# A change to a kernel

A Trainium2 kernel in raw Bass. Each change is traced through the code before it is run; then its result is given, and at the end why.

## The inputs

From the reference program:

~~~python
D_MODEL = 1024
BATCH = 1
SEQ = 512
DEPTH = 1
DEC_BATCH = 8
DEC_SEQ = 8
PAST_LEN = 4096
PAGE_SIZE = 128
D_MIX = D_MODEL
D_A = D_MIX // 2
D_B = D_MIX - D_A
DH_A = 128
H_A = D_A // DH_A
DH_B = 64
H_B = D_B // DH_B
CONV_W = 4
CHUNK = 64
R_DECAY = 64
R_AAA = 64
R_GATE = 128
D_A_IN = 4 * D_A + 2 * H_A
D_B_IN = 3 * D_B + R_DECAY + R_AAA + R_GATE
D_IN = D_A_IN + D_B_IN
N_EXPERTS = 16
N_GROUPS = 4
EXPERTS_PER_GROUP = N_EXPERTS // N_GROUPS
TOP_K = 2
D_EXP = 512
ALPHA = (2 * DEPTH) ** 0.25
BETA = (8 * DEPTH) ** -0.25
LN_EPS = 1e-5
GN_EPS_A = 1e-6
GN_EPS_B = 64e-5
kernel_name = 'hybrid_mlstm_rwkv7_moe_step'
_drawn_inputs = setup_inputs
def setup_inputs(seed: int = 0) -> dict:
    key = jax.random.key(seed)
    ks = iter(jax.random.split(key, 48))
    f32 = jnp.float32
    nrm = lambda shape, s=1.0: jax.random.normal(next(ks), shape, f32) * s
    return {
        'x_prompt': nrm((BATCH, SEQ, D_MODEL)),
        'x_sample': nrm((DEC_BATCH, DEC_SEQ, D_MODEL)),
        'state_mlstm_C': nrm((DEPTH, DEC_BATCH, H_A, DH_A, DH_A), 0.1),
        'state_mlstm_n': nrm((DEPTH, DEC_BATCH, H_A, DH_A), 0.1),
        'state_mlstm_m': nrm((DEPTH, DEC_BATCH, H_A)),
        'state_mlstm_conv': nrm((DEPTH, DEC_BATCH, CONV_W - 1, 2 * D_A)),
        'state_rwkv_S': nrm((DEPTH, DEC_BATCH, H_B, DH_B, DH_B), 0.1),
        'state_rwkv_shift': nrm((DEPTH, DEC_BATCH, D_B_IN)),
        'ln0_g': 1.0 + nrm((D_MODEL,), 0.02),
        'ln0_b': nrm((D_MODEL,), 0.02),
        'w_in': nrm((DEPTH, D_MODEL, D_IN), D_MODEL ** -0.5),
        'conv_w': nrm((DEPTH, CONV_W, 2 * D_A), CONV_W ** -0.5),
        'conv_b': nrm((DEPTH, 2 * D_A), 0.02),
        'b_i': nrm((DEPTH, H_A), 0.1),
        'b_f': 3.0 + nrm((DEPTH, H_A), 0.5),
        'gn_a_g': 1.0 + nrm((DEPTH, D_A), 0.02),
        'mu_shift': jax.random.uniform(next(ks), (DEPTH, D_B_IN), f32),
        'w0': jax.random.uniform(next(ks), (DEPTH, D_B), f32, minval=-4.0, maxval=0.0),
        'w2': nrm((DEPTH, R_DECAY, D_B), 0.5 * R_DECAY ** -0.5),
        'a0': nrm((DEPTH, D_B), 0.1),
        'a2': nrm((DEPTH, R_AAA, D_B), 0.5 * R_AAA ** -0.5),
        'g2': nrm((DEPTH, R_GATE, D_B), R_GATE ** -0.5),
        'k_k': 1.0 + nrm((DEPTH, D_B), 0.1),
        'k_a': 1.0 + nrm((DEPTH, D_B), 0.1),
        'r_k': nrm((DEPTH, H_B, DH_B), 0.1),
        'lnx_g': 1.0 + nrm((DEPTH, D_B), 0.02),
        'lnx_b': nrm((DEPTH, D_B), 0.02),
        'w_out': nrm((DEPTH, D_MIX, D_MODEL), BETA * D_MIX ** -0.5),
        'ln1_g': 1.0 + nrm((DEPTH, D_MODEL), 0.02),
        'ln1_b': nrm((DEPTH, D_MODEL), 0.02),
        'w_router': nrm((D_MODEL, N_EXPERTS), D_MODEL ** -0.5),
        'b_router': nrm((N_EXPERTS,), 0.01),
        'we_gate': nrm((DEPTH, N_EXPERTS, D_MODEL, D_EXP), D_MODEL ** -0.5),
        'we_up': nrm((DEPTH, N_EXPERTS, D_MODEL, D_EXP), D_MODEL ** -0.5),
        'we_down': nrm((DEPTH, N_EXPERTS, D_EXP, D_MODEL), BETA * D_EXP ** -0.5),
        'ln2_g': 1.0 + nrm((DEPTH, D_MODEL), 0.02),
        'ln2_b': nrm((DEPTH, D_MODEL), 0.02),
    }
def setup_inputs(seed=0):
    import zlib
    import numpy as np
    out = dict(_drawn_inputs(seed))
    spreads = {}
    factors = {'gn_a_g': 5.922, 'lnx_g': 8.0, 'lnx_b': 16.962, 'ln2_g': 8.645, 'ln2_b': 7.896}
    for name, (base, spread) in spreads.items():
        noise = np.random.default_rng([zlib.crc32(name.encode()), seed]).standard_normal(out[name].shape)
        drawn = base * np.exp(spread * noise) if base else spread * noise
        out[name] = jnp.asarray(drawn.astype(out[name].dtype))
    for name, factor in factors.items():
        out[name] = (out[name] * factor).astype(out[name].dtype)
    return out
~~~

## The kernel

This version passes the check below. Parts that the changes do not touch are left out, as marked.

~~~python
from contextlib import ExitStack
import math
import numpy as np
import concourse.bass as bass
import concourse.mybir as mybir
from concourse.alu_op_type import AluOpType as ALU
F32 = mybir.dt.float32
BF16 = mybir.dt.bfloat16
U32 = mybir.dt.uint32
ACT = mybir.ActivationFunctionType
AX = mybir.AxisListType
D, SEQ, NB, LS = 1024, 512, 8, 8
NS = NB * LS
N = SEQ + NS
TILES = SEQ // 128 + 1
PT = TILES - 1
KD = D // 128
DA, DB = 512, 512
HA, DHA = 4, 128
# ... lines 20 to 30 left out
def rows(i):
    return 128 if i < PT else NS
def cols(i):
    return slice(128 * i, 128 * i + rows(i))
def build(nc, dr, stage=9):
    with ExitStack() as ctx:
        def sem(name):
            return ctx.enter_context(nc.semaphore(name))
        arena = ctx.enter_context(nc.sbuf_tensor("arena", [128, 53200], F32))
        banks = ctx.enter_context(nc.psum_tensor("banks", [128, 4096], F32))
        bank = [banks[:, 512 * i:512 * i + 512] for i in range(8)]
        HALF = N // 2
        PAIR0 = 512 - HALF
        def pair(n):
            at = 1024 * (n % 2) + PAIR0
# ... lines 46 to 61 left out
        keep = Region(0, KEEP)
        ident = keep(128)
# ... lines 64 to 70 left out
        sel = keep(HA, 128)
        headsel = keep(2)
        seqmask = keep(NB)
        NPRM = 74
        prmc = keep(NPRM)
# ... lines 76 to 79 left out
        gn_a, lnx_g, lnx_b = keep(DA), keep(DB), keep(DB)
        hg = keep(TILES, D)
# ... lines 82 to 88 left out
        S = keep(NJ, 128)
# ... lines 90 to 95 left out
        woldb = keep(HA, 12)
        colg = keep(3, TILES, HA)
# ... lines 98 to 102 left out
        outs = keep(5, 128)
        mv = keep(TILES, 2)
        st6 = keep(2, 6)
# ... lines 106 to 111 stand in the diff
        x = hg
        ln_rows, ln_cols = outs[0:16, 0, :], outs[:, 1, 0:16]
        t1 = Region(KEEP, T1)
        raw = [t1(604) for _ in range(2)]
        t1_after_raw = t1.at
# ... lines 117 to 121 left out
        shrows, cvrows, nrows = g(14, 128), g(8, 128), g(128)
        g = Region(t1_after_raw + N + DB + 585 + 14 * 128, T1)
        LI, LF, bb, mm, d0, d1, wsr, emt, ta_, tb_ = (g(N) for _ in range(10))
        m0r, mprev, blast, mlast, wold = g(8), g(12), g(12), g(12), g(12)
        gbias, gw = keep(2), g(KD, 64)
        assert g.at <= KEEP + T1
# ... lines 128 to 139 left out
        xwm = c.at
# ... lines 141 to 158 left out
        xT = t2(KD, N)
# ... lines 160 to 188 left out
        ones, before = (keep(64).bitcast(BF16) for _ in range(2))
# ... lines 190 to 204 left out
        for at in (KEEP + T1, arr_off(arr)):
# ... lines 206 to 220 left out
        q_ = Sems()
# ... lines 222 to 230 left out
        def wcol(n):
# ... lines 232 to 234 left out
            if n < 22 and what in (MV, MO):
                return (2 + what // MO) * DA + 128 * j
            if n < 22:
                return DA_IN + DB * (R_, K_, V_).index(what) + 128 * j
            return DA * ((n - 22) % 2) + 128 * ((n - 22) // 2)
# ... lines 240 to 252 left out
        def Q(c):
            return slice(32 * c, 32 * c + 32)
        LOW, HIGH = slice(0, 64), slice(64, 128)
        PAIRS = ((0, Q(0), Q(1)), (1, Q(2), Q(3)))
        def hooks(i, l):
            return ("Z", "U", "O", "G")[l] if i else None
        MU, CWR, CBR, KKR, KAR, W0R, A0R, RKR = 0, 14, 46, 54, 58, 62, 66, 70
# ... lines 260 to 265 left out
        def sa(ap):
            return ap[:, SEQ:N].rearrange("p (b t) -> p b t", b=NB)
        def wide(ap, n):
# ... lines 269 to 274 stand in the diff
                if i == 0:
                    for v, name in ((0, "ln0_g"), (1, "ln0_b")):
                        sp.dma_start(ln_rows[8 * v:8 * v + 8], flat(dr[name], KD)).then_inc(x_loaded[1], 16)
            for n in range(SLOTS):
                if n >= NW:
# ... lines 280 to 285 stand in the diff
                        sp.dma_start(dr["x_kept"][128 * i:128 * i + rows(i), :], x[0:rows(i), i, :]).then_inc(q_["x_kept"], 16)
                if n == 1:
                    for ap, name in ((ln_g, "ln0_g"), (ln_b, "ln0_b")):
# ... lines 289 to 292 left out
                    for ap, name, w in ((gn_a, "gn_a_g", DA), (lnx_g, "lnx_g", DB), (lnx_b, "lnx_b", DB)):
                        sp.dma_start(ap, brow(dr[name][0], w)).then_inc(q_["gn_loaded"], 16)
            stored = 0
            def store(dst, src, **kw):
                nonlocal stored
                stored += 1
                sp.dma_start(dst, src, **kw).then_inc(q_["stored"], 16)
# ... lines 300 to 308 left out
            store(dr["p_m"][0].rearrange("b h -> h b"), mrow[0:HA, 3:4], allow_slow_non_contiguous=True)
            store(dr["s_m"][0].rearrange("b h -> h b"), mrow[0:HA, 4:12], allow_slow_non_contiguous=True)
# ... lines 311 to 321 left out
            for h in range(HB):
                sp.wait_ge(q_["ss_read"], h + 1)
                store(dr["s_S"][0, :, h].rearrange("b v k -> v b k"), Sld[64 * (h % 2):64 * (h % 2) + 64, h // 2, :, :])
                if h == HB - 1:
                    sp.wait_ge(q_["ss_projected"], HB)
                    sp.wait_ge(q_["x_kept"], 16 * TILES)
                    for i in range(TILES):
                        sp.dma_start(xln[0:rows(i), i, :], dr["x_kept"][128 * i:128 * i + rows(i), :]).then_inc(q_["x_back"], 16)
            sp.wait_ge(q_["stored"], 16 * stored)
            sp.wait_ge(q_["hb_done"], TILES)
            for ap, src, w in ((l1g, dr["ln1_g"][0], D), (l1b, dr["ln1_b"][0], D), (l2g, dr["ln2_g"][0], D), (l2b, dr["ln2_b"][0], D), (brr, dr["b_router"], NE)):
                sp.dma_start(ap, brow(src, w)).then_inc(q_["x_back"], 16)
# ... lines 334 to 338 left out
            def expert_w(e_, p_):
                wgu, wd = wexp[p_]
                for g_, name in enumerate(("we_gate", "we_up")):
                    sp.dma_start(wgu[:, g_], dr[name][0, bass.ds(e_, 1)].rearrange("a (p k) c -> p (a k) c", k=KD)).then_inc(wgu_loaded[p_], 16)
# ... lines 343 to 375 left out
        def _(pool):
            step = [0]
            def link(ins):
                step[0] += 1
                ins.then_inc(q_["pool_step"], 1)
                pool.wait_ge(q_["pool_step"], step[0])
# ... lines 382 to 386 left out
            pool.nop().then_inc(q_["consts_made"], 1)
# ... lines 388 to 434 left out
            pool.nop().then_inc(q_["consts_made"], 1)
# ... lines 436 to 455 left out
            pool.memset(vext[:, :, :, 128:129], 1.0).then_inc(q_["consts_made"], 1)
# ... lines 457 to 464 left out
            pool.memset(qpad, 0.0).then_inc(q_["consts_made"], 1)
# ... lines 466 to 530 left out
            link(pool.tensor_tensor(ident2, ident[:, 0:64], ident[:, 64:128], ALU.add))
# ... lines 532 to 559 left out
        def _(act):
            step = [0]
            def link(ins):
# ... lines 563 to 581 stand in the diff
                for k in range(4):
                    v = bank[2 * (i % 2)][:, 128 * k:128 * k + rows(i)]
                    ins = act.activation(xT[:, k, cols(i)], v, ACT.Identity, bias=ln_cols[:, 8 + k:9 + k], scale=ln_cols[:, k:k + 1])
                ins.then_inc(q_["xt_ready"], 1)
            for i in range(TILES):
                n = rows(i)
# ... lines 588 to 597 stand in the diff
                act.wait_ge(q_["slot_projected"], n + 1)
                if k >= 2:
                    act.wait_ge(q_["raw_used"], k - 1)
                    act.wait_ge(q_["raw_collected"], k - 1)
                elif k == 0:
                    act.wait_ge(q_["consts_made"], 2)
                    act.wait_ge(q_["ln0_steps"], 3)
                rw, both_ = raw[k % 2], pair(n)
                A, B = both_[:, 0:SEQ], both_[:, SEQ:N]
                if n < 22:
                    sv = rw[:, 513:585].rearrange("p (b t) -> p b t", b=NB)
                    act.copy(sv[:, :, 0], shiftc[:, shift_tile(n), :])
                    act.copy(rw[:, 1:513], A)
                    act.copy(sv[:, :, 1:9], B.rearrange("p (b t) -> p b t", b=NB)).then_inc(q_["slot_read"], 1)
                else:
                    sv = rw[:, 515:603].rearrange("p (b t) -> p b t", b=NB)
                    c = 4 * ((n - 22) % 2) + (n - 22) // 2
                    if k < 16:
                        act.copy(rw[:, 0:3], resets[:, 0:SEQ:128][:, 0:3])
                    act.copy(sv[:, :, 0:3], convc[:, c, :].rearrange("p (b w) -> p b w", b=NB))
                    act.copy(rw[:, 3:515], A)
                    act.copy(sv[:, :, 3:11], B.rearrange("p (b t) -> p b t", b=NB)).then_inc(q_["slot_read"], 1)
            act.wait_ge(q_["gate_steps"], 1)
            act.activation(ta_[0:HA, :], ta_[0:HA, :], ACT.Exp).then_inc(q_["gate_exps"], 1)
            act.wait_ge(q_["gate_steps"], 2)
            act.activation(tb_[0:HA, :], ta_[0:HA, :], ACT.Ln).then_inc(q_["gate_exps"], 1)
            to_raw(0)
            act.wait_ge(q_["gate_steps"], 3)
            act.activation(wint[0:HA, :], wint[0:HA, :], ACT.Exp)
            act.activation(wsr[0:HA, :], wsr[0:HA, :], ACT.Exp)
# ... lines 628 to 641 stand in the diff
                act.activation(E2, L, ACT.Exp)
                act.activation(E3, L, ACT.Exp, scale=-1.0)
                act.activation(em[:, j, :], lmid[:, j, :], ACT.Exp).then_inc(q_["decays"], 1)
            def post(j):
                act.wait_ge(q_["post_projected"], j + 1)
                act.copy(bon[:, 0:PT, 2 * j:2 * j + 2], bank[7][:, 0:8].rearrange("p (i h) -> p i h", h=2))
                act.copy(bon[0:NS, PT, 2 * j:2 * j + 2], bank[7][0:NS, 8:10])
                act.copy(vtok[:, 0:PT, 128 * j:128 * j + 128], bank[6].rearrange("p (i f) -> p i f", i=PT))
                act.copy(vtok[0:NS, PT, 128 * j:128 * j + 128], bank[7][0:NS, 128:256]).then_inc(q_["post_read"], 1)
            def to_heads(j, what):
# ... lines 652 to 654 left out
                if what == MV:
                    act.copy(vext[:, 0:PT, j, 0:128], A)
                    act.copy(vext[0:NS, PT, j, 0:128], B).then_inc(q_["slot_read"], 1)
                else:
                    if j == 0:
                        act.wait_ge(q_["x_kept"], 16 * TILES)
                    act.activation(hg[:, 0:PT, 128 * j:128 * j + 128], A, ACT.Tanh, scale=0.5)
# ... lines 662 to 667 stand in the diff
                    post(j - 1)
                to_raw(slot_of(j, V_))
                act.wait_ge(q_["lora_projected"], j + 1)
                if j:
                    act.wait_ge(q_["rwkv_made"], j)
                for dst, A, B, hb in ((ld, bank[4], bank[5][:, 0:NS], HW0), (a_, bank[6], bank[7][:, 256:256 + NS], HA0)):
                    act.activation(dst[:, 0:SEQ], A[:, :], ACT.Tanh, bias=dprm[:, hb + j:hb + j + 1], scale=0.5)
                    ins = act.activation(dst[:, SEQ:N], B, ACT.Tanh, bias=dprm[:, hb + j:hb + j + 1], scale=0.5)
# ... lines 676 to 679 left out
                act.activation(nrm[:, 0:SEQ], bank[4][:, :], ACT.Sqrt)
                act.activation(nrm[:, SEQ:N], bank[5][:, 0:NS], ACT.Sqrt).then_inc(q_["norms"], 1)
            def silu_tanh(k):
                act.wait_ge(q_["raw_used"], 15 + k)
                act.activation(th, zc, ACT.Tanh, scale=0.5).then_inc(q_["silu_tanh"], 1)
            def head_std(h):
                act.wait_ge(q_["ha_moments"], h + 1)
                act.activation(rstd, mv[:, :, 1], ACT.Sqrt).then_inc(q_["ha_std"], 1)
            def unit(h):
# ... lines 689 to 691 left out
                for i in range(TILES):
                    n = rows(i)
                    src = bank[6][:, 128 * i:128 * i + 128] if i < PT else bank[7][0:NS, 0:128]
                    ins = act.activation(kw[0:n, i, :], src, ACT.Copy, scale=colg[0:n, 1, i, h:h + 1])
# ... lines 696 to 701 left out
                for i in range(TILES):
                    n = rows(i)
                    src = bank[6][:, 128 * i:128 * i + 128] if i < PT else bank[7][0:NS, 128:192]
                    ins = act.activation(dm[0:n, i, 0:n], src, ACT.Exp, bias=colg[0:n, 0, i, h:h + 1])
# ... lines 706 to 714 left out
                act.copy(hh[0:NS, PT, :], bank[5][0:NS, 129:258]).then_inc(q_["num_read"], 1)
# ... lines 716 to 735 left out
            def recur(i, what):
# ... lines 737 to 739 left out
                if what == "Z":
                    act.wait_ge(q_["z_projected"], i + 1)
                    act.copy(Zs[0:n], bank[6][0:n, :]).then_inc(q_["z_read"], 1)
                if what == "O":
                    act.wait_ge(q_["o_projected"], i + 1)
                    act.copy(hg[0:n, i, DA:D], bank[6 if i < PT else 4][0:n, :]).then_inc(q_["o_read"], 1)
                if what == "G":
                    act.wait_ge(q_["hb_moments"], i + 1)
                    act.activation(sqs[0:n], sqs[0:n], ACT.Sqrt, scale=1.0 / DHB).then_inc(q_["hb_std"], 1)
            def gate_copy(i):
# ... lines 750 to 752 left out
                act.copy(gate_b[0:rows(i)], bank[7][0:rows(i), :]).then_inc(q_["gate_read"], 1)
            def h_copy(i):
                n = rows(i)
                at = (6, 6, 0)[i] if i < 3 else 4
# ... lines 757 to 763 left out
            for i in range(TILES):
# ... lines 765 to 774 left out
                if i < PT:
# ... lines 776 to 781 left out
                    act.copy(X64[i % 2][Q(1), :, Q(0)], bank[2][Q(1), 0:256].rearrange("p (h s) -> p h s", h=HB)).then_inc(q_["inverse_copied"], 1)
                    recur(i - 1, hooks(i, 2))
                    act.wait_ge(q_["inverse_projected"], 4 * i + 3)
                    act.copy(W64[HIGH], bank[4][HIGH, :].rearrange("p (h s) -> p h s", h=HB)).then_inc(q_["inverse_copied"], 1)
# ... lines 786 to 790 left out
                for l in range(LV):
                    for q in range(2):
                        if l:
                            act.wait_ge(q_["w_projected"], ix(l, q) + 1)
                            act.copy(W[q][0:n, :, 0:n], bank[q][0:n, :].rearrange("p (h t) -> p h t", h=4)[:, :, 0:n]).then_inc(q_["w_read"], 1)
# ... lines 796 to 798 left out
            for j in range(NJ):
# ... lines 800 to 802 left out
                act.copy(SsT[64:128, j], bank[2 * (j % 2) + 1][64:128, :].rearrange("p (b v) -> p b v", b=NB)).then_inc(q_["st_read"], 1)
            act.wait_ge(q_["sample_turned"], 3)
            act.copy(zt, bank[6].rearrange("p (j v t) -> p j v t", j=NJ, v=2)).then_inc(q_["exps_done"], 1)
# ... lines 806 to 810 left out
            def row_std(stat, n):
                act.wait_ge(q_["ln_moments"], TILES + stat)
                act.activation(rstd[0:n, 0:1], mv[0:n, 0, 1:2], ACT.Sqrt).then_inc(q_["ln_std"], 1)
# ... lines 814 to 842 left out
            def expert(it, p_, last=False):
                e_ = 2 * it + p_
                A, B = bank[2 * p_], bank[2 * p_ + 1]
                for hf, (dst, src) in enumerate(((hsl[:, NARROW], B[:, 0:128]), (hsl[:, WIDE], A[:, 0:256]))):
                    act.wait_ge(q_["hidden"], 2 * e_ + hf + 1)
                    act.wait_ge(q_["hid_ready"], 2 * e_ + hf + 1)
                    act.activation(dst, src, ACT.Silu).then_inc(q_["hid_silu"], 1)
# ... lines 850 to 854 left out
                act.copy(ysb[:, 512:768], bank[5][:, 0:256]).then_inc(q_["y_slots_ready"], 1)
# ... lines 856 to 859 left out
                for r in range(4):
                    act.dma_start(slots[64:96, 256 * r:256 * r + 256], ysb[Q(r), 512:768]).then_inc(q_["y_stored"], 16)
# ... lines 862 to 867 left out
            with act.If(over):
                act.wait_ge(q_["combined"], TILES)
                for i in range(TILES):
                    n = rows(i)
                    act.wait_ge(q_["all_turned"], i + 1)
                    for q in range(2):
                        v = bank[6 + q].rearrange("p (a b) -> p a b", a=4)[:, :, 0:n]
                        ins = act.copy(dxT[:, 4 * q:4 * q + 4, cols(i)], v)
# ... lines 876 to 882 left out
            for i in range(TILES):
                n = rows(i)
                act.wait_ge(q_["ln_moments"], 2 * TILES + i + 1)
                act.activation(rstd[0:n, i:i + 1], mv[0:n, i, 1:2], ACT.Sqrt).then_inc(q_["ln_std"], 1)
        @block.vector
        def _(dve):
            step = [0]
            def link(ins):
                step[0] += 1
                ins.then_inc(q_["dve_step"], 1)
                dve.wait_ge(q_["dve_step"], step[0])
# ... lines 894 to 900 stand in the diff
                n = rows(i)
                for q in range(2):
                    ins = dve.bn_stats(out=st2[0:n, q, :], in_=x[0:n, i, 512 * q:512 * q + 512])
                link(ins)
                link(dve.bn_aggr(out=mv[0:n, i, :], in_=st2[0:n]))
                dve.tensor_scalar(mv[0:n, i, 1:2], mv[0:n, i, 1:2], 1e-5, None, ALU.add).then_inc(q_["ln_moments"], 1)
            def x_scales(i):
                n = rows(i)
                dve.wait_ge(q_["ln_std"], i + 1)
# ... lines 910 to 915 stand in the diff
                    ins = dve.tensor_scalar(xT[:, k, cols(i)], v, ln_cols[:, k:k + 1], ln_cols[:, 8 + k:9 + k], ALU.mult, ALU.add)
                ins.then_inc(q_["xt_high"], 1)
            def x_kept(i):
                n = rows(i)
                xi = x[0:n, i, :]
                dve.wait_ge(q_["ln0_loaded"], 32)
                dve.wait_ge(q_["x_turned"], i + 2)
# ... lines 923 to 940 stand in the diff
            dve.tensor_copy(convc, bank[4][:, 186:378].rearrange("p (a b) -> p a b", a=8))
            dve.tensor_copy(ncol, bank[4][:, 378:410]).then_inc(q_["ln0_steps"], 1)
            dve.wait_ge(q_["ln0_steps"], 3)
            dve.tensor_scalar(dprm[:, HW0:HW0 + 4], prmc[:, W0R:W0R + 4], 0.5, None, ALU.mult)
            dve.tensor_scalar(dprm[:, HA0:HA0 + 4], prmc[:, A0R:A0R + 4], 0.5, None, ALU.mult)
            link(dve.tensor_scalar(dprm[:, OMKA:OMKA + 4], prmc[:, KAR:KAR + 4], -1.0, 1.0, ALU.mult, ALU.add))
            def shift(n, dst):
                dve.wait_ge(q_["slot_read"], n + 1)
                k = raw_of(n)
                rw, m = raw[k % 2], P(MU + shift_tile(n))
# ... lines 951 to 955 left out
                dve.wait_ge(q_["raw_used"], k + 1)
            def gate_rows():
# ... lines 958 to 967 stand in the diff
                dve.tensor_scalar(ta_[R], ta_[R], 1.0, None, ALU.add).then_inc(q_["gate_steps"], 1)
                dve.wait_ge(q_["gate_exps"], 2)
                link(dve.scalar_tensor_tensor(out=LF[R], in0=LF[R], scalar=0.0, in1=tb_[R], op0=ALU.min, op1=ALU.subtract))
                dve.wait_ge(q_["consts_made"], 2)
                dve.tensor_tensor_scan(bb[R], resets[R], LF[R], 0.0, ALU.mult, ALU.add)
                dve.tensor_copy(d0[R], LF[R])
                dve.tensor_copy(d1[R], LI[R])
                link(dve.tensor_tensor(mprev[R, 4:12], LF[R, SEQ:N:LS], m0r[R], ALU.add))
                link(dve.tensor_tensor(d1[R, SEQ:N:LS], mprev[R, 4:12], LI[R, SEQ:N:LS], ALU.max))
                link(dve.memset(d0[R, SEQ:N:LS], NEG))
                link(dve.tensor_tensor_scan(mm[R], d0[R], d1[R], 0.0, ALU.add, ALU.max))
                dve.memset(mprev[R, 0:1], 0.0)
                dve.tensor_copy(mprev[R, 1:4], mm[R, 127:384:128])
                dve.tensor_copy(mprev[R, 4:12], m0r[R])
                for dst, src in ((blast, bb), (mlast, mm)):
                    dve.tensor_copy(dst[R, 0:4], src[R, 127:SEQ:128])
                    ins = dve.tensor_copy(dst[R, 4:12], src[R, SEQ + LS - 1:N:LS])
                link(ins)
                dve.tensor_copy(mrow[R], mlast[R])
                link(dve.tensor_tensor(blast[R], blast[R], mlast[R], ALU.subtract))
                dve.tensor_tensor(wold[R], blast[R], mprev[R], ALU.add)
                link(dve.tensor_tensor(rbm[R], bb[R], mm[R], ALU.subtract))
                dve.tensor_tensor(pr(wint[R]), pr(rbm[R]), wide(mprev[R, 0:4], 128), ALU.add)
                dve.tensor_tensor(sa(wint[R]), sa(rbm[R]), wide(mprev[R, 4:12], LS), ALU.add)
                link(dve.tensor_tensor(LI[R], LI[R], bb[R], ALU.subtract))
# ... lines 993 to 1002 stand in the diff
            dve.wait_ge(q_["lora_in"], 1)
            dve.tensor_scalar(sgl, sgl, 0.5, 0.5, ALU.mult, ALU.add)
            c1 = 0.5 * SQRT_E
# ... lines 1006 to 1011 stand in the diff
                dve.tensor_tensor(sq, kk, kk, ALU.mult).then_inc(q_["squares"], 1)
                dve.wait_ge(q_["tanhs"], j + 1)
# ... lines 1014 to 1031 left out
                link(dve.tensor_scalar(tmp, a_, P(KAR + j), dprm[:, OMKA + j:OMKA + j + 1], ALU.mult, ALU.add))
                link(dve.tensor_tensor(kr2, kr, tmp, ALU.mult))
                dve.tensor_tensor(kap[:, j, :], kr2, E3, ALU.mult)
                dve.scalar_tensor_tensor(out=nrm, in0=r_, scalar=P(RKR + j), in1=kr2, op0=ALU.mult, op1=ALU.mult).then_inc(q_["rwkv_made"], 1)
            def conv_tap(h, p_, t):
                n, k = 22 + 2 * h + p_, 14 + 2 * h + p_
                rw, c = raw[k % 2], 4 * p_ + h
                if t == 0:
                    dve.wait_ge(q_["slot_read"], n + 1)
                    link(dve.tensor_scalar(zc[:, 0:600], rw[:, 0:600], P(CWR + c), P(CBR + c), ALU.mult, ALU.add))
                    return
                ins = dve.scalar_tensor_tensor(out=zc[:, 0:600], in0=rw[:, t:600 + t], scalar=P(CWR + 8 * t + c), in1=zc[:, 0:600],
# ... lines 1044 to 1063 left out
            def head_norm(h, part):
# ... lines 1065 to 1071 left out
                if part == 1:
# ... lines 1073 to 1076 left out
                    dve.tensor_scalar(mv[:, :, 1], mv[:, :, 1], 1e-6, None, ALU.add).then_inc(q_["ha_moments"], 1)
# ... lines 1078 to 1086 left out
            def unit(h):
# ... lines 1088 to 1092 left out
                dve.wait_ge(q_["consts_made"], 4)
# ... lines 1094 to 1127 left out
                for b in range(NB):
                    src = (bank[5], bank[6], bank[7])[b // 3][:, 129 * (b % 3):129 * (b % 3) + 129]
# ... lines 1130 to 1196 left out
            for i in range(TILES):
# ... lines 1198 to 1201 left out
                for s_ in range(4):
                    q, w = s_ // 2, s_ % 2
                    dve.wait_ge(q_["grams"], 4 * i + s_ + 1)
                    for odd in range(2):
                        src = bank[2 * (s_ % 3) + odd][0:n, :].rearrange("p (h v t) -> p h v t", h=2, v=2)[:, :, :, 0:n]
# ... lines 1207 to 1266 left out
            def norm_rows(y, n, stat):
# ... lines 1268 to 1271 left out
                dve.tensor_scalar(mv[0:n, 0, 1:2], mv[0:n, 0, 1:2], 1e-5, None, ALU.add).then_inc(q_["ln_moments"], 1)
# ... lines 1273 to 1275 left out
                dve.scalar_tensor_tensor(out=y, in0=y, scalar=rstd[0:n, 0:1], in1=l1b[0:n], op0=ALU.mult, op1=ALU.add).then_inc(q_["ln1_done"], 1)
# ... lines 1277 to 1412 left out
            def last_moments(i):
# ... lines 1414 to 1419 left out
                dve.tensor_scalar(mv[0:n, i, 1:2], mv[0:n, i, 1:2], 1e-5, None, ALU.add).then_inc(q_["ln_moments"], 1)
                link(dve.scalar_tensor_tensor(out=y, in0=y, scalar=mv[0:n, i, 0:1], in1=l2g[0:n], op0=ALU.subtract, op1=ALU.mult))
            def last_gain(i):
# ... lines 1423 to 1425 left out
                link(dve.reciprocal(rstd[0:n, i:i + 1], rstd[0:n, i:i + 1]))
                dve.scalar_tensor_tensor(out=y, in0=y, scalar=rstd[0:n, i:i + 1], in1=l2b[0:n], op0=ALU.mult, op1=ALU.add).then_inc(q_["y_ready"], 1)
# ... lines 1428 to 1456 left out
            step[0] = steps_before
            with dve.Else():
# ... lines 1459 to 1464 stand in the diff
            for i in range(TILES):
                n = rows(i)
                pe.wait_ge(q_["x_normed"], i + 1)
                if i >= 2:
                    pe.wait_ge(q_["xt_ready"], i - 1)
                    pe.wait_ge(q_["xt_high"], i - 1)
# ... lines 1471 to 1489 stand in the diff
                if n >= 2:
                    pe.wait_ge(q_["slot_read"], n - 1)
                A, B = bank[2 * (n % 2)], bank[2 * (n % 2) + 1]
                w = wring[:, n % NW]
                if 2 <= n < 22 and (n - 2) % 5 in (MV, MO):
                    for i in range(TILES):
                        dst = A[:, 128 * i:128 * i + 128] if i < PT else B[0:NS, 0:128]
                        for k in range(KD):
                            ins = pe.matmul(dst, xT[:, k, cols(i)], w[:, k, :], start=k == 0, stop=k == KD - 1)
                else:
                    out = pair(n)
                    for k in range(KD):
                        for c in (slice(0, HALF), slice(HALF, N)):
                            ins = pe.matmul(out[:, c], w[:, k, :], xT[:, k, c], start=k == 0, stop=k == KD - 1)
                ins.then_inc(q_["slot_projected"], 1)
            def both(A, B, lhs, rhs):
                pe.matmul(A, lhs, rhs[:, 0:SEQ], start=True, stop=True)
# ... lines 1507 to 1520 stand in the diff
                    pe.matmul(bank[7][0:rows(i), 2 * i:2 * i + 2], nrm[:, cols(i)], headsel, start=True, stop=True)
                for i in range(TILES):
                    dst = bank[6][:, 128 * i:128 * i + 128] if i < PT else bank[7][0:NS, 128:256]
                    ins = pe.transpose(dst, vr[:, cols(i)], ident)
# ... lines 1525 to 1536 stand in the diff
                    pe.wait_ge(q_["post_read"], j)
                both(bank[4][:, :], bank[5][:, 0:NS], w2a2[0:64, 128 * j:128 * j + 128], wlal[0:64])
# ... lines 1539 to 1543 left out
            def unit(h):
# ... lines 1545 to 1550 left out
                pe.wait_ge(q_["gate_exps"], 3)
                both(bank[4][:, :], bank[5][:, 0:NS], sel[0:HA, h, :], wint[0:HA]).then_inc(q_["rows_spread"], 1)
                pe.wait_ge(q_["qk_ready"], 2 * h + 2)
                for i in range(TILES):
                    dst = bank[6][:, 128 * i:128 * i + 128] if i < PT else bank[7][0:NS, 0:128]
                    ins = pe.transpose(dst, kT[h % 2][:, cols(i)], ident)
# ... lines 1557 to 1560 left out
                pe.matmul(bank[6][:, :], sel[0:HA, h, :], rbm[0:HA, 0:SEQ], start=True, stop=False)
                pe.matmul(bank[6].rearrange("p (i t) -> p i t", i=PT), ident, neg_p.unsqueeze(1).to_broadcast([128, PT, 128]), start=False, stop=True)
                pe.matmul(bank[7][0:NS, 128:192], sel[0:HA, h, 0:NS], rbm[0:HA, SEQ:N], start=True, stop=False)
                pe.matmul(bank[7][0:NS, 128:192], ident[0:NS, 0:NS], neg_s[0:NS], start=False, stop=True).then_inc(q_["log_weights"], 1)
                pe.wait_ge(q_["q_scaled"], h + 1)
                for i in range(TILES):
                    kq = bank[4][:, 128 * i:128 * i + 128] if i < PT else bank[5][0:NS, NS:2 * NS]
                    ins = pe.matmul(kq, kT[h % 2][:, cols(i)], qT[h % 2][:, cols(i)], start=True, stop=True)
# ... lines 1569 to 1621 left out
            pe.transpose(bank[4][0:36, 0:128], nnew.rearrange("p b h -> p (b h)"), ident).then_inc(q_["sample_turned"], 1)
            pe.wait_ge(q_["sample_written"], 1)
            def recur(i, what):
# ... lines 1625 to 1682 left out
                if what == "G":
# ... lines 1684 to 1687 left out
                    pe.matmul(bank[7][0:n, :], sgl[:, cols(i)], g2w, start=True, stop=True).then_inc(q_["g_projected"], 1)
            def turn_h(i):
                n = rows(i)
                at = (6, 6, 0)[i] if i < 3 else 4
# ... lines 1692 to 1819 left out
            def mix(i):
# ... lines 1821 to 1829 left out
                at = 2 * (i % 2) if i else 4
# ... lines 1831 to 1888 left out
            def expert(it, p_, last=False):
# ... lines 1890 to 1903 left out
                pe.transpose(bank[5][:, 256:384], hid[:, NARROW], ident).then_inc(q_["hid_turned"], 1)
# ... lines 1905 to 1956 left out
def flat(src, n):
    v = src[0] if len(src.shape) > 1 else src
    if len(v.shape) == 2:
        w = v.shape[1]
        return v.rearrange("a (b f) -> (a b) f", f=128) if w >= 128 else v.rearrange("(a b) c -> a (b c)", b=128 // w)
    return v.rearrange("(a f) -> a f", f=128)
# ... lines 1963 to 1979 left out
    arrays, dr = {}, {}
    for name in INS:
        arrays[name] = np.ascontiguousarray(inputs[name])
        dr[name] = nc.dram_tensor(name, arrays[name].shape, F32, kind="ExternalInput").ap()
    for name, shape in OUTS:
        dr[name] = nc.dram_tensor(name, shape, F32, kind="ExternalOutput").ap()
    for name, shape in SCRATCH.items():
        dr[name] = nc.dram_tensor(name, shape, F32, kind="Internal").ap()
# ... lines 1988 to 1990 left out
~~~

## The check

Each version is built for the chip and then run in the instruction-level simulator with its race detector on. The run must end, and the outputs must be finite and agree with the reference within bounds. A version can fail by a data race, a semaphore race, a deadlock, NaN or inf, wrong values, a read of memory that it has not written, or a refusal by the build. The simulator fills memory that was never written with NaN and refuses most reads of bytes that still belong to an earlier tile. The race detector takes semaphore waits and drains, with what follows from them, as order. Queue order serves between TensorE's matmuls and transposes, except in the row-tile case below; on another engine it does not order a compute instruction's write after an earlier compute instruction's read, whatever the distance. It also counts as data races, when nothing orders them, two engines on one PSUM bank and 32-partition quadrant, reads included; two matmuls from different row tiles of one tiling mode into one bank and quadrant; and two Pool instructions in which different Q7 cores both read or both write the same 16 partitions, the cores being counted from each operand's start partition. A wait on an engine's compute instruction covers its earlier compute instructions. Most reads of SBUF or PSUM bytes last written under another tensor's name are refused, padding included.

## Change 1, to the kernel above

~~~diff
--- before.py
+++ after.py
@@ -106,6 +106,7 @@
         rstd = keep(TILES)
         ssum, sqs = keep(HB), keep(HB)
         diag = keep(6)
+        unread = keep(1)
         prow = keep(128)
         ln_g = arena[:, arr_off(arr):arr_off(arr) + D]
         ln_b = arena[:, arr_off(arr) + D:arr_off(arr) + 2 * D]
@@ -269,6 +270,20 @@
             return ap.unsqueeze(2).to_broadcast([ap.shape[0], ap.shape[1], n])
         @block.sync
         def _(sp):
+            def small_loads():
+                sp.dma_start(shrows[0:NB, :, :], dr["state_rwkv_shift"][0].rearrange("b (a f) -> b a f", f=128)).then_inc(q_["hist_loaded"], 16)
+                sp.dma_start(cvrows[0:24, :, :], dr["state_mlstm_conv"][0].rearrange("b w (a f) -> (b w) a f", f=128)).then_inc(q_["hist_loaded"], 16)
+                sp.dma_start(nrows[0:NB * HA, :], dr["state_mlstm_n"][0].rearrange("b h d -> (b h) d")).then_inc(q_["hist_loaded"], 16)
+                for k, (name, at) in enumerate((("mu_shift", MU), ("conv_w", CWR), ("conv_b", CBR), ("k_k", KKR),
+                                                ("k_a", KAR), ("w0", W0R), ("a0", A0R), ("r_k", RKR))):
+                    src = dr[name]
+                    n = int(np.prod(src.shape)) // 128
+                    sp.dma_start(prow[at:at + n, :], flat(src, n)).then_inc(q_["hist_loaded"], 16)
+                sp.wait_ge(q_["ln0_steps"], 1)
+                for v, name in ((0, "b_i"), (1, "b_f")):
+                    sp.dma_start(gw[:, :, 32 * v:32 * v + HA], dr["w_in"][0, :, 4 * DA + HA * v:4 * DA + HA * v + HA].rearrange("(k p) c -> p k c", p=128)).then_inc(q_["gate_loaded"], 16)
+                    sp.dma_start(gbias[0:HA, v:v + 1], dr[name].rearrange("a h -> h a"), allow_slow_non_contiguous=True).then_inc(q_["gate_loaded"], 16)
+                sp.dma_start(m0r[0:HA, :], dr["state_mlstm_m"][0].rearrange("b h -> h b"), allow_slow_non_contiguous=True).then_inc(q_["gate_loaded"], 16)
             for i in range(TILES):
                 src = dr["x_prompt"][0, 128 * i:128 * i + 128, :] if i < PT else dr["x_sample"].rearrange("b t d -> (b t) d")
                 sp.dma_start(x[0:rows(i), i, :], src).then_inc(x_loaded[i], 16)
@@ -280,6 +295,8 @@
                     sp.wait_ge(q_["slot_projected"], n - NW + 1)
                 c = wcol(n)
                 sp.dma_start(wring[:, n % NW, :, :], dr["w_in"][0, :, c:c + 128].rearrange("(k p) c -> p k c", p=128)).then_inc(w_loaded[n % NW], 16)
+                if n == 0:
+                    small_loads()
                 if n == 5:
                     sp.wait_ge(q_["ln0_done"], TILES)
                     for i in range(TILES):
@@ -563,19 +580,8 @@
                 step[0] += 1
                 ins.then_inc(q_["act_step"], 1)
                 act.wait_ge(q_["act_step"], step[0])
-            act.wait_ge(q_["ln0_steps"], 1)
-            for v, name in ((0, "b_i"), (1, "b_f")):
-                act.dma_start(gw[:, :, 32 * v:32 * v + HA], dr["w_in"][0, :, 4 * DA + HA * v:4 * DA + HA * v + HA].rearrange("(k p) c -> p k c", p=128)).then_inc(q_["gate_loaded"], 16)
-                act.dma_start(gbias[0:HA, v:v + 1], dr[name].rearrange("a h -> h a"), allow_slow_non_contiguous=True).then_inc(q_["gate_loaded"], 16)
-            act.dma_start(m0r[0:HA, :], dr["state_mlstm_m"][0].rearrange("b h -> h b"), allow_slow_non_contiguous=True).then_inc(q_["gate_loaded"], 16)
-            act.dma_start(shrows[0:NB, :, :], dr["state_rwkv_shift"][0].rearrange("b (a f) -> b a f", f=128)).then_inc(q_["hist_loaded"], 16)
-            act.dma_start(cvrows[0:24, :, :], dr["state_mlstm_conv"][0].rearrange("b w (a f) -> (b w) a f", f=128)).then_inc(q_["hist_loaded"], 16)
-            act.dma_start(nrows[0:NB * HA, :], dr["state_mlstm_n"][0].rearrange("b h d -> (b h) d")).then_inc(q_["hist_loaded"], 16)
-            for k, (name, at) in enumerate((("mu_shift", MU), ("conv_w", CWR), ("conv_b", CBR), ("k_k", KKR),
-                                            ("k_a", KAR), ("w0", W0R), ("a0", A0R), ("r_k", RKR))):
-                src = dr[name]
-                n = int(np.prod(src.shape)) // 128
-                act.dma_start(prow[at:at + n, :], flat(src, n)).then_inc(q_["hist_loaded"], 16)
+            act.wait_ge(q_["consts_made"], 1)
+            act.activation(unread[0:1, :], ident[0:1, 0:1], ACT.Sqrt)
             def xt_low(i):
                 act.wait_ge(q_["x_turned"], i + 2)
                 act.wait_ge(q_["ln0_steps"], 2)
@@ -588,10 +594,10 @@
                 xi = x[0:n, i, :]
                 act.wait_ge(q_["ln_moments"], i + 1)
                 act.activation(rstd[0:n, i:i + 1], mv[0:n, i, 1:2], ACT.Sqrt).then_inc(q_["ln_std"], 1)
+                act.wait_ge(q_["x_scaled"], i + 1)
+                act.activation(xi, xi, ACT.Identity, bias=mv[0:n, i, 0:1], scale=rstd[0:n, i:i + 1]).then_inc(q_["x_normed"], 1)
                 if i:
                     xt_low(i - 1)
-                act.wait_ge(q_["x_scaled"], i + 1)
-                act.activation(xi, xi, ACT.Identity, bias=mv[0:n, i, 0:1], scale=rstd[0:n, i:i + 1]).then_inc(q_["x_normed"], 1)
             xt_low(PT)
             def to_raw(n):
                 k = raw_of(n)
@@ -628,14 +634,15 @@
             act.activation(emt[0:HA, :], mm[0:HA, :], ACT.Exp, scale=-1.0)
             act.activation(wold[0:HA, :], wold[0:HA, :], ACT.Exp).then_inc(q_["gate_exps"], 1)
             to_raw(1)
-            act.wait_ge(q_["gates_on_pe"], 3)
-            for a in range(3):
-                act.copy(colg[:, a, 0:PT, :], bank[5][:, 20 * a:20 * a + 16].rearrange("p (i h) -> p i h", h=HA))
-                act.copy(colg[0:NS, a, PT, :], bank[5][0:NS, 20 * a + 16:20 * a + 20])
-            act.copy(woldb, bank[5][:, 64:112].rearrange("p (h c) -> p h c", h=HA)).then_inc(q_["gate_exps"], 1)
             act.wait_ge(q_["shifted"], 2)
             act.activation(wlal[0:64, :], wlal[0:64, :], ACT.Tanh)
             act.activation(sgl, sgl, ACT.Tanh, scale=0.5).then_inc(q_["lora_in"], 1)
+            def gate_columns():
+                act.wait_ge(q_["gates_on_pe"], 3)
+                for a in range(3):
+                    act.copy(colg[:, a, 0:PT, :], bank[5][:, 20 * a:20 * a + 16].rearrange("p (i h) -> p i h", h=HA))
+                    act.copy(colg[0:NS, a, PT, :], bank[5][0:NS, 20 * a + 16:20 * a + 20])
+                act.copy(woldb, bank[5][:, 64:112].rearrange("p (h c) -> p h c", h=HA)).then_inc(q_["gate_exps"], 1)
             def exps(j):
                 act.wait_ge(q_["decay_args"], j + 1)
                 act.activation(E1, tmp, ACT.Exp)
@@ -662,6 +669,8 @@
                     act.activation(hg[0:NS, PT, 128 * j:128 * j + 128], B, ACT.Tanh, scale=0.5).then_inc(q_["slot_read"], 1)
             for j in range(NJ):
                 to_raw(slot_of(j, R_))
+                if j == 0:
+                    gate_columns()
                 to_raw(slot_of(j, K_))
                 to_heads(j, MV)
                 if j:
@@ -894,7 +903,6 @@
             dve.memset(gw, 0.0).then_inc(q_["ln0_steps"], 1)
             link(dve.memset(mv, 1.0))
             link(dve.memset(colg, 1.0))
-            dve.memset(hg[64:128, PT, :], 0.0)
             st2 = st6
             def x_moments(i):
                 dve.wait_ge(x_loaded[i], 48 if i == 1 else 16)
@@ -910,6 +918,10 @@
                 link(dve.reciprocal(rstd[0:n, i:i + 1], rstd[0:n, i:i + 1]))
                 dve.scalar_tensor_tensor(out=mv[0:n, i, 0:1], in0=mv[0:n, i, 0:1], scalar=-1.0, in1=rstd[0:n, i:i + 1], op0=ALU.mult, op1=ALU.mult).then_inc(q_["x_scaled"], 1)
             def xt_high(i):
+                if i == 0:
+                    dve.wait_ge(q_["x_turned"], 1)
+                    dve.tensor_copy(ln_cols, bank[5][:, 0:16]).then_inc(q_["ln0_steps"], 1)
+                    dve.wait_ge(q_["ln0_steps"], 2)
                 dve.wait_ge(q_["x_turned"], i + 2)
                 for k in range(4, KD):
                     v = bank[2 * (i % 2) + 1][:, 128 * (k - 4):128 * (k - 4) + rows(i)]
@@ -923,18 +935,14 @@
                 link(dve.tensor_tensor(xi, xi, ln_g[0:n], ALU.mult))
                 dve.tensor_tensor(xi, xi, ln_b[0:n], ALU.add).then_inc(q_["ln0_done"], 1)
             x_moments(0)
-            dve.wait_ge(q_["x_turned"], 1)
-            dve.tensor_copy(ln_cols, bank[5][:, 0:16]).then_inc(q_["ln0_steps"], 1)
-            dve.wait_ge(q_["ln0_steps"], 2)
+            dve.memset(hg[64:128, PT, :], 0.0)
             for i in range(TILES):
+                x_scales(i)
                 if i + 1 < TILES:
                     x_moments(i + 1)
-                x_scales(i)
                 if i:
                     xt_high(i - 1)
             xt_high(PT)
-            for i in range(3):
-                x_kept(i)
             dve.wait_ge(q_["gates_on_pe"], 1)
             dve.tensor_copy(prmc, bank[4][:, 0:NPRM])
             dve.tensor_copy(shiftc, bank[4][:, 74:186].rearrange("p (a b) -> p a b", a=14))
@@ -958,10 +966,11 @@
                 R = slice(0, HA)
                 dve.wait_ge(q_["gates_on_pe"], 2)
                 dve.wait_ge(q_["gate_loaded"], 80)
-                dve.tensor_scalar(LI[R, 0:SEQ], bank[6][R, :], gbias[R, 0:1], None, ALU.add)
-                dve.tensor_scalar(LI[R, SEQ:N], bank[7][R, 0:NS], gbias[R, 0:1], None, ALU.add)
-                dve.tensor_copy(LF[R, 0:SEQ], bank[6][32:32 + HA, :])
-                link(dve.tensor_copy(LF[R, SEQ:N], bank[7][32:32 + HA, 0:NS]))
+                for half in range(2):
+                    c = slice(HALF * half, HALF * half + HALF)
+                    dve.tensor_scalar(LI[R, c], bank[6][32 * half:32 * half + HA, 0:HALF], gbias[R, 0:1], None, ALU.add)
+                    ins = dve.tensor_copy(LF[R, c], bank[6][64 + 32 * half:64 + 32 * half + HA, 0:HALF])
+                link(ins)
                 link(dve.tensor_scalar(LF[R], LF[R], gbias[R, 1:2], None, ALU.add))
                 dve.scalar_tensor_tensor(out=ta_[R], in0=LF[R], scalar=-1.0, in1=LF[R], op0=ALU.mult, op1=ALU.min).then_inc(q_["gate_steps"], 1)
                 dve.wait_ge(q_["gate_exps"], 1)
@@ -993,10 +1002,9 @@
                 dve.tensor_tensor(pr(wsr[R]), pr(LI[R]), wide(blast[R, 0:4], 128), ALU.add)
                 dve.tensor_tensor(sa(wsr[R]), sa(LI[R]), wide(blast[R, 4:12], LS), ALU.add).then_inc(q_["gate_steps"], 1)
             gate_rows()
-            for i in range(3, TILES):
+            for i in range(TILES):
                 x_kept(i)
             dve.wait_ge(q_["gn_loaded"], 96)
-            dve.wait_ge(q_["gates_on_pe"], 3)
             shift(0, wlal)
             shift(1, sgl)
             dve.nop().then_inc(q_["shifted"], 2)
@@ -1006,6 +1014,8 @@
             for j in range(NJ):
                 if j:
                     dve.wait_ge(q_["post_projected"], j)
+                else:
+                    dve.wait_ge(q_["gates_on_pe"], 3)
                 shift(slot_of(j, R_), r_)
                 shift(slot_of(j, K_), kr)
                 link(dve.tensor_scalar(kk, kr, P(KKR + j), None, ALU.mult))
@@ -1459,6 +1469,14 @@
                 last_norms(combine)
         @block.tensor
         def _(pe):
+            def histories():
+                pe.wait_ge(q_["hist_loaded"], 128 + 48)
+                pe.transpose(bank[4][:, 0:NPRM], prow[0:NPRM, :], ident[0:NPRM, 0:NPRM])
+                for t in range(14):
+                    pe.transpose(bank[4][:, 74 + 8 * t:82 + 8 * t], shrows[0:NB, t, :], ident[0:NB, 0:NB])
+                for t in range(8):
+                    pe.transpose(bank[4][:, 186 + 24 * t:210 + 24 * t], cvrows[0:24, t, :], ident[0:24, 0:24])
+                pe.transpose(bank[4][:, 378:410], nrows[0:32, :], ident[0:32, 0:32]).then_inc(q_["gates_on_pe"], 1)
             pe.wait_ge(q_["consts_made"], 1)
             pe.wait_ge(x_loaded[1], 48)
             pe.transpose(bank[5][:, 0:16], ln_rows, ident[0:16, 0:16]).then_inc(q_["x_turned"], 1)
@@ -1471,19 +1489,15 @@
                 for k in range(KD):
                     ins = pe.transpose(bank[2 * (i % 2) + k // 4][:, 128 * (k % 4):128 * (k % 4) + n], x[0:n, i, 128 * k:128 * k + 128], ident[0:n, 0:n])
                 ins.then_inc(q_["x_turned"], 1)
-            pe.wait_ge(q_["hist_loaded"], 128 + 48)
-            pe.transpose(bank[4][:, 0:NPRM], prow[0:NPRM, :], ident[0:NPRM, 0:NPRM])
-            for t in range(14):
-                pe.transpose(bank[4][:, 74 + 8 * t:82 + 8 * t], shrows[0:NB, t, :], ident[0:NB, 0:NB])
-            for t in range(8):
-                pe.transpose(bank[4][:, 186 + 24 * t:210 + 24 * t], cvrows[0:24, t, :], ident[0:24, 0:24])
-            pe.transpose(bank[4][:, 378:410], nrows[0:32, :], ident[0:32, 0:32]).then_inc(q_["gates_on_pe"], 1)
+                if i == PT - 1:
+                    histories()
             pe.wait_ge(q_["xt_ready"], TILES)
             pe.wait_ge(q_["xt_high"], TILES)
             pe.wait_ge(q_["gate_loaded"], 80)
             for k in range(KD):
-                pe.matmul(bank[6][0:64, :], gw[:, k, :], xT[:, k, 0:SEQ], start=k == 0, stop=k == KD - 1)
-                ins = pe.matmul(bank[7][0:64, 0:NS], gw[:, k, :], xT[:, k, SEQ:N], start=k == 0, stop=k == KD - 1)
+                for q in range(4):
+                    half = q % 2
+                    ins = pe.matmul(bank[6][Q(q), 0:HALF], gw[:, k, 32 * (q // 2):32 * (q // 2) + 32], xT[:, k, HALF * half:HALF * half + HALF], start=k == 0, stop=k == KD - 1)
             ins.then_inc(q_["gates_on_pe"], 1)
             def slot(n):
                 pe.wait_ge(w_loaded[n % NW], 16 * (n // NW + 1))
@@ -1507,14 +1521,14 @@
                 return pe.matmul(B, lhs, rhs[:, SEQ:N], start=True, stop=True)
             slot(0)
             slot(1)
-            pe.wait_ge(q_["gate_exps"], 3)
-            for a, src in enumerate((LI, wsr, emt)):
-                for i in range(TILES):
-                    pe.transpose(bank[5][0:rows(i), 20 * a + 4 * i:20 * a + 4 * i + 4], src[0:HA, cols(i)], ident[0:HA, 0:HA])
-            for h in range(HA):
-                ins = pe.matmul(bank[5][:, 64 + 12 * h:76 + 12 * h], sel[0:HA, h, :], wold[0:HA, :], start=True, stop=True)
-            ins.then_inc(q_["gates_on_pe"], 1)
-            pe.wait_ge(q_["gate_exps"], 4)
+            def gate_columns():
+                pe.wait_ge(q_["gate_exps"], 3)
+                for a, src in enumerate((LI, wsr, emt)):
+                    for i in range(TILES):
+                        pe.transpose(bank[5][0:rows(i), 20 * a + 4 * i:20 * a + 4 * i + 4], src[0:HA, cols(i)], ident[0:HA, 0:HA])
+                for h in range(HA):
+                    ins = pe.matmul(bank[5][:, 64 + 12 * h:76 + 12 * h], sel[0:HA, h, :], wold[0:HA, :], start=True, stop=True)
+                ins.then_inc(q_["gates_on_pe"], 1)
             def post(j):
                 pe.wait_ge(q_["rwkv_made"], j + 1)
                 for i in range(TILES):
@@ -1525,12 +1539,15 @@
                 ins.then_inc(q_["post_projected"], 1)
             for j in range(NJ):
                 slot(slot_of(j, R_))
+                if j == 0:
+                    gate_columns()
                 slot(slot_of(j, K_))
                 slot(slot_of(j, MV))
                 if j:
                     post(j - 1)
                 slot(slot_of(j, V_))
                 if j == 0:
+                    pe.wait_ge(q_["gate_exps"], 4)
                     pe.wait_ge(q_["lora_in"], 1)
                 else:
                     pe.wait_ge(q_["norms"], j)
~~~

### Trace

1. The diff, hunk by hunk:
   - `unread = keep(1)`: one more float in the kept region.
   - sync: `small_loads()` puts the history loads (`shrows`, `cvrows`, `nrows`, `prow`) and the gate loads (`gw`, `gbias`, `m0r`) after weight slot 0. Semaphores `hist_loaded`, `gate_loaded`.
   - act: those loads go; a `Sqrt` of `ident[0:1, 0:1]` into `unread` comes in. The normalisation moves before `xt_low(i - 1)`.
   - act: `gate_columns()` moves from before the lora tanh to after `to_raw` of slot R_ of j=0 (bank 5, `gate_exps` 4).
   - vector: the `hg[64:128, PT]` memset, the `ln_cols` copy, `x_scales`, `x_kept` and the wait on `gates_on_pe` 3 move. `gate_rows` reads only bank 6, by quadrants.
   - tensor: `histories()` runs after turn 3 (bank 4). The gate matmuls become four quadrants of bank 6. `gate_columns()` moves after slot R_, and the wait on `gate_exps` 4 moves before the first lora matmul.

2. Space: `keep(1)` adds 4 bytes per partition. The constant `KEEP` is left out, so no total can be formed. `prow` moves by one float, and fp32 stays on a multiple of 4.

3. Load counts. `hist_loaded` receives 3 + 8 = 11 increments of 16 = 176, and the tensor engine waits for `128 + 48` = 176. `gate_loaded` receives 2·2 + 1 = 5, so 80, and both readers wait for 80. Both are full totals, so no partial DMA count is trusted. Does the `gw` load race with `dve.memset(gw, 0.0)`? `sp.wait_ge(q_["ln0_steps"], 1)` precedes it, and the memset carries that increment. The histories no longer wait for it. Their targets are separate allocations, and a wait-free predecessor there to check is the `gw` memset. `gw` comes from the later `g`, after ten rows of N beyond the base at `14 * 128`, so it does not lie on the history rows if the first `g` starts with the N, DB and 585 blocks; those lines are left out. Sync cannot block here: the memset needs nothing from it.

4. The new activation. `act.wait_ge(q_["consts_made"], 1)` is the wait the tensor engine uses before its first read of `ident`. The input is 1 by 1, the output is `unread[0:1, :]`, 1 by 1, and nothing reads it. The pool's first increment has no printed dependence on act.

5. Start-up order, traced for a cycle.
   - i=0: vector does `x_moments(0)` (`ln_moments` 1); act sets `ln_std` 1; vector `x_scales(0)` gives `x_scaled` 1; act gives `x_normed` 1. Tensor fills banks 0 and 1, `x_turned` 2.
   - i=1: `x_moments(1)` came before, so act has `ln_moments` 2, then `x_scaled` 2 and `x_normed` 2, then `xt_low(0)` waits `x_turned` 2 and `ln0_steps` 2. Vector, after `x_scales(1)` and `x_moments(2)`, reaches `xt_high(0)`, waits `x_turned` 1 and copies `ln_cols`: `ln0_steps` 2. No cycle.
   - i=3: act needs `ln_moments` 4 (vector trip 2) and `x_scaled` 4, behind `xt_high(1)`, which needs `x_turned` 3 from tensor i=1. It is met. Tensor i=3 waits `xt_ready` 2, the end of act trip 2.
   - i=4: act needs `x_scaled` 5, behind `xt_high(2)`, which needs `x_turned` 4 from tensor i=2. Tensor i=4 waits `xt_ready` 3 after act trip 3. All are met.

6. Does any data in this stretch lose its order? `x_moments(i + 1)` reuses `st2`, but the previous `bn_aggr` is linked. `x_scales(i)` rewrites `mv[:, i, 0]`, whose `bn_aggr` was linked too, and act reads it after `x_scaled`. The late `ln_cols` copy reads bank 5; until it runs, tensor writes banks 0 to 3, and bank 4 in `histories()` only after it. Bank 5 is next written in `gate_columns`, after `xt_high` reached `TILES`. The `hg[64:128, PT, :]` memset touches partitions 64 to 127, and `x[0:64, 4]` is the loaded part.

7. `histories()` at i = PT - 1 = 3 writes bank 4 and raises `gates_on_pe` to 1. `hist_loaded` needs sync past slot 0 only. Vector waits for 1 before copying bank 4; the next printed writer of bank 4 is the lora matmul, behind `lora_in`, which follows `shifted`, which follows those copies. `LI` and `LF` may lie on `cvrows` and `nrows`, but are written after `gates_on_pe` 2, which covers the earlier transposes.

8. Gate matmuls. HALF = 576 // 2 = 288 columns, 1152 bytes, within bank 6.
   - q=0: `gw` columns 0-31, tokens 0-287, partitions 0-31. q=1: the same weights, tokens 288-575, partitions 32-63.
   - q=2 and q=3: `gw` columns 32-63, partitions 64-95 and 96-127.
   - Vector: `LI` from `32 * half`, `LF` from `64 + 32 * half`. For half=1 that is 32 and 96, which matches.

   Four groups are open in one bank at once; does one `start` clear another? The Trainium skill's PSUM page says groups in different quadrants of one bank are independent. These are column tiles with all 128 rows, so the row-tile conflict does not arise, and starts at 0/32/64/96 are legal. `tensor_scalar` reads PSUM at partition 32 with its pointer scalar in SBUF at 0: different memories, and one tensor input. `link(ins)` waits on the last copy and covers the other three. Each column of `LI` and `LF` is written.

9. `gate_columns` and bank 5. Tensor: slot 0, slot 1, slot R_ (waits `slot_read` 1), then `gate_exps` 3, transposes, `gates_on_pe` 3. Act: `to_raw(1)`, `shifted`, lora tanh, `to_raw` of R_, then the wait for 3. `shifted` needs `gate_rows`, `x_kept` and the two shifts, and no longer `gates_on_pe` 3. Vector then waits for 3 at j=0; tensor reaches it without a further act read. Slot K_ waits `slot_read` 2 and MV waits 3, both given before act's column copies. Those slots use banks 0 to 3. Tensor writes bank 5 again only after `gate_exps` 4, before `both(bank[4]...)`. No cycle and no bank conflict.

10. Does the later vector wait expose `LI`, `wsr`, `emt` or `wold` to an overwrite while tensor reads them? Before it, vector now also does `shift(0, wlal)`, `shift(1, sgl)` and the `tensor_scalar` on `sgl`. The gate rows begin at `t1_after_raw + N + DB + 585 + 14 * 128`; blocks of N, DB and 585 fit `wlal`, lora weights and a shift scratch below them. The allocation lines are left out, so this is consistent rather than proved. Act writes only `raw`, `wlal` and `sgl` there. `r_`, `kr` and the rest come after `dve.wait_ge(q_["gates_on_pe"], 3)`. A pool write ordered only by `shifted` would be exposed; no printed line shows one.

11. `x_kept` for all tiles now follows `gate_rows`. Sync at n == 5 waits for `ln0_done` 5. Tiles 3 and 4 already stood there, and `gate_rows` needs only slot 0's weights and the gate loads, issued at n=0. `ln0_loaded` comes at n=1. `x_kept` precedes the wait on `gn_loaded`, so sync is released. Act's writes to `hg` wait for `x_kept`.

12. The printed lines give order and correct values for all that moved. The riskiest new access is the lora shifts' write while tensor still reads the gate rows, closed by their placement below the gate rows' base and by the `gates_on_pe` 3 wait before `r_`. Next is the four-quadrant accumulation in bank 6, closed by the quadrant rule and matching indices. The forecast is a pass; what remains is the hidden layout and pool lines.

Verdict before the run: it passes the check (chance of passing: 82 in 100).

### Result

The version passed the check. It also gave the right result on a Trainium2 chip.

## Why change 1 passed

A near version failed with a data race:

~~~text
RaceCondition: Single-core race (core 0)
WRITE(arena) without proper synchronization with prior op WRITE(arena) which is Activation instruction #1, but this WRITE is only synchronized with Activation instructions through #0.
Prior Instruction I-884 : ACT Activation wait:S[consts_made]>=1 out=[dt.float32@arena_set+26252:[[53200, 1], [1, 1]]] in=[dt.float32@arena_set:[[53200, 1], [1, 1]], 0, 1, 0] func=ActivationFunctionType.Sqrt 
Current Instruction I-886 : ACT Activation wait:S[ln_moments]>=1 out=[dt.float32@arena_set+26252:[[53200, 128], [1, 1]]] in=[dt.float32@arena_set+26231:[[53200, 128], [1, 1]], 0, 1, 0] func=ActivationFunctionType.Sqrt  update:S[ln_std]++1
~~~

From that version to this one:

~~~diff
--- before.py
+++ after.py
@@ -107,4 +107,5 @@
         ssum, sqs = keep(HB), keep(HB)
         diag = keep(6)
+        unread = keep(1)
         prow = keep(128)
         ln_g = arena[:, arr_off(arr):arr_off(arr) + D]
@@ -581,5 +582,5 @@
                 act.wait_ge(q_["act_step"], step[0])
             act.wait_ge(q_["consts_made"], 1)
-            act.activation(rstd[0:1, 0:1], ident[0:1, 0:1], ACT.Sqrt)
+            act.activation(unread[0:1, :], ident[0:1, 0:1], ACT.Sqrt)
             def xt_low(i):
                 act.wait_ge(q_["x_turned"], i + 2)
~~~

The place that breaks most easily is the new warm-up activation. It is act's first compute instruction, and its result is never used, so no semaphore follows it. Its target is `unread[0:1, :]`, a float that `unread = keep(1)` reserves and that no other printed line names. With no second access to those bytes, nothing has to be ordered with it.

The near version wrote `rstd[0:1, 0:1]` instead. The next act compute instruction is the `Sqrt` into `rstd[0:n, i:i + 1]` with i = 0. Its only wait is `ln_moments` >= 1, which vector raises without waiting for act. The message shows this pair: I-884, waiting on `consts_made`, and I-886, waiting on `ln_moments`, both write at `arena_set+26252`, and the second is "only synchronized with Activation instructions through #0". The rule, from the check and the message: act's queue order does not order two writes to the same bytes; a wait or an explicit drain must.

Two other parts of the change hold on printed lines. The four accumulations in bank 6 lie in different quadrants, which the PSUM page of the Trainium skill calls independent. The moved `gate_columns` keeps its pair of waits, `gates_on_pe` 3 and `gate_exps` 4.

The trace in hindsight. The forecast was right. Steps 2 and 4 decide the warm-up write: a float of its own, and "nothing reads it". Step 4 did not state the other half, that nothing else writes it, nor that reusing a live buffer would race on act's own queue; step 12 therefore ranked the lora shifts as riskiest and left the warm-up out.

Step 6 holds in "Bank 5 is next written in `gate_columns`": `slot(0)` and `slot(1)` come earlier but write only banks 0 to 3. Step 11 is wrong in one detail: `gate_rows` does not need slot 0's weights. The gate matmuls that it waits for use `gw` and `xT` and stand before `slot(0)`, and act's first two `gate_exps` stand before `to_raw(0)`. The conclusion that sync is released still holds.

Steps 3, 10 and 12 rested on left-out allocation and pool lines. The simulator pass settles their layout and ordering doubts for the checker; the chip run gave right values.

To carry over. When a dummy activation is added to an engine's start, check that its output bytes are touched by nothing else, or that waits or drains order it against every other access there.
